# A change to a kernel

A Trainium2 kernel in raw Bass. Each change is traced through the code before it is run; then its result is given, and at the end why.

## The inputs

From the reference program:

~~~python
D_MODEL = 1024
BATCH = 1
SEQ = 512
DEPTH = 1
DEC_BATCH = 1
DEC_SEQ = 64
PAST_LEN = 256
CHUNK = 64
GLA_HEADS = 4
GLA_DK = 64
GLA_DV = 128
GLA_LOWRANK = 16
GLA_TAU = 16.0
GLA_BLOCK = 16
ATT_HEADS = 8
ATT_KV_HEADS = 2
ATT_HD = 64
IDX_HEADS = 4
IDX_DIM = 64
TOPK_MAX = 256
D_FF = 2816
EPS = 1e-6
GLA_QK = GLA_HEADS * GLA_DK
GLA_V = GLA_HEADS * GLA_DV
ATT_Q = ATT_HEADS * ATT_HD
ATT_KV = ATT_KV_HEADS * ATT_HD
MIX_WIDTH = GLA_V + ATT_Q
IN_WIDTH = 2 * GLA_QK + GLA_V + GLA_LOWRANK + GLA_V + ATT_Q + 2 * ATT_KV + IDX_HEADS * IDX_DIM + IDX_DIM + IDX_HEADS
kernel_name = 'hybrid_gla_dsa_macaron_stream_step'
_drawn_inputs = setup_inputs
def setup_inputs(seed: int = 0) -> dict:
    key = jax.random.key(seed)
    ks = iter(jax.random.split(key, 40))
    f32 = jnp.float32
    def nrm(shape, scale):
        return jax.random.normal(next(ks), shape, f32) * scale
    def gain(shape):
        return 1.0 + 0.02 * jax.random.normal(next(ks), shape, f32)
    D = D_MODEL
    return {
        'x_prompt': nrm((BATCH, SEQ, D), 1.0),
        'x_sample': nrm((DEC_BATCH, DEC_SEQ, D), 1.0),
        'c_prompt': nrm((BATCH, D), 1.0),
        'c_sample': nrm((DEC_BATCH, D), 1.0),
        'cache_k': nrm((DEPTH, DEC_BATCH, PAST_LEN, ATT_KV_HEADS, ATT_HD), 1.0),
        'cache_v': nrm((DEPTH, DEC_BATCH, PAST_LEN, ATT_KV_HEADS, ATT_HD), 1.0),
        'cache_idx_k': nrm((DEPTH, DEC_BATCH, PAST_LEN, IDX_DIM), 1.0),
        'state_gla': nrm((DEPTH, DEC_BATCH, GLA_HEADS, GLA_DK, GLA_DV), 0.5),
        'w_ada': nrm((DEPTH, D, 9 * D), 0.5 * D ** -0.5),
        'b_ada': nrm((DEPTH, 9 * D), 0.02),
        'g_ffn1': gain((DEPTH, D)),
        'w1_gate': nrm((DEPTH, D, D_FF), D ** -0.5),
        'w1_up': nrm((DEPTH, D, D_FF), D ** -0.5),
        'w1_down': nrm((DEPTH, D_FF, D), D_FF ** -0.5),
        'g_mix': gain((DEPTH, D)),
        'w_in': nrm((DEPTH, D, IN_WIDTH), D ** -0.5),
        'w_a2': nrm((DEPTH, GLA_LOWRANK, GLA_QK), GLA_LOWRANK ** -0.5),
        'b_a': nrm((DEPTH, GLA_QK), 0.1),
        'g_gla': gain((DEPTH, GLA_DV)),
        'g_q': gain((DEPTH, ATT_HD)),
        'g_k': gain((DEPTH, ATT_HD)),
        'w_out': nrm((DEPTH, MIX_WIDTH, D), MIX_WIDTH ** -0.5),
        'g_ffn2': gain((DEPTH, D)),
        'w2_gate': nrm((DEPTH, D, D_FF), D ** -0.5),
        'w2_up': nrm((DEPTH, D, D_FF), D ** -0.5),
        'w2_down': nrm((DEPTH, D_FF, D), D_FF ** -0.5),
        'g_out': gain((DEPTH, D)),
    }
def setup_inputs(seed=0):
    import zlib
    import numpy as np
    out = dict(_drawn_inputs(seed))
    spreads = {}
    factors = {'cache_k': 23.844,
     'state_gla': 3.783,
     'g_ffn1': 8.0,
     'g_gla': 179.603,
     'g_q': 200.0,
     'g_k': 25.048,
     'g_ffn2': 22.531,
     'g_out': 21.742,
     'cache_v': 8.0,
     'cache_idx_k': 6.005}
    for name, (base, spread) in spreads.items():
        noise = np.random.default_rng([zlib.crc32(name.encode()), seed]).standard_normal(out[name].shape)
        drawn = base * np.exp(spread * noise) if base else spread * noise
        out[name] = __import__('jax').numpy.asarray(drawn.astype(out[name].dtype))
    for name, factor in factors.items():
        out[name] = (out[name] * factor).astype(out[name].dtype)
    return out
~~~

## The kernel

This version passes the check below. Parts that the changes do not touch are left out, as marked.

~~~python
from contextlib import ExitStack
import numpy as np
import concourse.bass as bass
from concourse import mybir
ALU = mybir.AluOpType
ACT = mybir.ActivationFunctionType
F32 = mybir.dt.float32
F32R = mybir.dt.float32r
I32 = mybir.dt.int32
P = 128
D = 1024
KD = D // P
DFF = 2816
NF = DFF // P
NPROMPT = 512
NSAMPLE = 64
T = NPROMPT + NSAMPLE
HALF = T // 2
PAST = 256
LSAMPLE = PAST + NSAMPLE
CREDIT = 2
LAG = 4
SPARE = 2
GLA_HEADS, GLA_DK, GLA_DV, LOWRANK, GBLOCK = 4, 64, 128, 16, 16
TAU = 16.0
HEADS, KV_HEADS, HD = 8, 2, 64
PER_KV = HEADS // KV_HEADS
IDX_HEADS = 4
EPS = 1e-6
TOPK_PROMPT = min(256, NPROMPT // 4)
TOPK_SAMPLE = min(256, LSAMPLE // 4)
INADMISSIBLE = -3.0e38
TAKEN = -3.4e38
DROPPED = -1.0e30
IQ, IK, GA, AK, AV, AQ, GR, GQ, GK, GV = 0, 2, 3, 4, 5, 6, 10, 14, 16, 18
NZ = 22
BESIDE = (9 * KD - 2 * KD) // 2
MIXER_LOADS = 16 * 7
DOWN_PARTS = ((0, 6), (6, 5), (11, 6), (17, 5))
TILES = [(P * i, P, P * (i + 1), TOPK_PROMPT // 8) for i in range(4)] + [(NPROMPT, NSAMPLE, LSAMPLE, TOPK_SAMPLE // 8)]
SAMPLE = 4
ATTENTION_ORDER = (0, SAMPLE, 1, 2, 3)
CONST_AT = {}
# ... lines 44 to 46 left out
NCONST = sum(w for _, w in CONST_AT.values())
FAR = 1.0e30
FARTHEST = 3.4e38
def program(nc, I, O):
    with ExitStack() as ctx:
# ... lines 52 to 116 left out
        after = at[0]
# ... lines 118 to 124 left out
        v_tok = place("v_tok", [P, 2, 4 * GLA_DV])
        k_tok = place("k_tok", [P, 2 * P])
        k_block = place("k_block", [P, 8, 2 * P])
        attn = place("attn", [P, 2, GLA_HEADS, P])
        assert at[0] <= g_at
        k_dec = place("k_dec", [P, 2, T], F32, offset=cond_at)
# ... lines 131 to 134 left out
        def c(name, rows=P):
            a, w = CONST_AT[name]
            return const[0:rows, a:a + w]
        ident = c("ident")
# ... lines 139 to 145 left out
        acc = ctx.enter_context(nc.psum_tensor("acc", [P, 4, 512], F32))
        aux = ctx.enter_context(nc.psum_tensor("aux", [P, 4, 512], F32))
        def sem(name):
            return ctx.enter_context(nc.semaphore(name))
        def accumulator(b):
            return acc[:, 2 * b:2 * b + 2, 0:HALF]
# ... lines 152 to 159 left out
        def halves(ap):
            return ap.rearrange("p (a n) -> p a n", a=2)
# ... lines 162 to 182 left out
        qk_sq, qk_ss, qk_rms, qk_rstd, qk_wide, qk_ready, keys_joined = (
            sem(n) for n in ("qk_sq", "qk_ss", "qk_rms", "qk_rstd", "qk_wide", "qk_ready", "keys_joined"))
        v_turned, v_ready = sem("v_turned"), sem("v_ready")
        tok_made, tok_ready, block_ready, attn_made, attn_ready, u_made, s_ready, inter_made, o_ready, s_first = (
            sem(n) for n in ("tok_made", "tok_ready", "block_ready", "attn_made", "attn_ready", "u_made",
                             "s_ready", "inter_made", "o_ready", "s_first"))
        o_within, attn_zero, q_zero, q_apart = sem("o_within"), sem("attn_zero"), sem("q_zero"), sem("q_apart")
        gla_sq, gla_ss, gla_rms, gla_rstd, gla_wide, gla_scaled, gla_done = (
# ... lines 191 to 196 left out
        Y_POOL, Y_VECTOR = (1, 3, 6), (0, 2, 4, 5, 7)
# ... lines 198 to 200 left out
        SLOTS = len(TILES) * HEADS
        STEPS = T // GBLOCK
        PAIRS = SLOTS // 2
        BESIDE_Z = 12
        FIRST_UNIT = 14
        MIX_ORDER = (4, 5, 6, 7, 0, 1, 2, 3)
        def gla_steps(p):
            first = 10 + 5 * min(p - BESIDE_Z - 1, 2) + 4 * max(p - BESIDE_Z - 3, 0)
            if p == BESIDE_Z:
                return list(range(10))
            return list(range(first, first + (5 if p < BESIDE_Z + 3 else 4))) if p < PAIRS else []
        def pair_of(unit, quarter):
            place_in_order = 4 * (unit - FIRST_UNIT) + quarter - 4
            return (place_in_order // 2, place_in_order % 2) if place_in_order >= 0 else (-1, place_in_order % 2)
# ... lines 215 to 218 left out
        def state_slot(n):
            return (n + n // (NPROMPT // GBLOCK)) % 9
        def first_free(n):
            return n - 7 + n // (NPROMPT // GBLOCK)
# ... lines 223 to 304 left out
        def _(pool):
# ... lines 306 to 341 left out
            paired(Z0 + NZ, 2)
            pool.wait_ge(z_ready, NZ + SPARE)
            pool.wait_ge(split, WOUT + 2 + CREDIT)
            pool.memset(attn[:, :, :, :], 0.0).then_inc(attn_zero, 1)
            pool.wait_ge(attn_zero, 1)
            pool.wait_ge(mixer_in, MIXER_LOADS)
            for i, (t0, nt, _, _) in enumerate(TILES):
                for half in range(nt // (4 * GBLOCK)):
                    blocks = slice(4 * half, 4 * half + 4)
                    pool.wait_ge(tok_ready, i + 1)
                    if i:
                        pool.wait_ge(u_made, 8 * i - 4 + 4 * half)
                    pool.tensor_tensor(
                        k_block[0:nt, blocks, :],
                        k_tok[0:nt, :].rearrange("p (o n) -> p o n", o=1).to_broadcast([nt, 4, 2 * P]),
                        c("block", nt)[:, blocks].rearrange("p (n o) -> p n o", o=1).to_broadcast([nt, 4, 2 * P]),
                        ALU.mult).then_inc(block_ready, 1)
            paired(WOUT + 2, KD)
            ahead(FFN2, DOWN2, 0)
            pool.wait_ge(rstd_ready, 8)
            for n, k in enumerate(Y_POOL):
                pool.wait_ge(y_gained, n + 1)
                pool.tensor_tensor(y[:, k, :], y[:, k, :], rstd[:, :], ALU.mult).then_inc(y_pool_ready, 1)
        @block.scalar
        def _(act):
# ... lines 367 to 444 left out
            def z_pair(i):
                for j in range(2):
                    round_unit(i * 16 + (8 * Z0 + 32), i * 2 + (Z0 + 2 + j), j)
                    act.wait_ge(used, i * 2 + (Z0 + j + 1 + CREDIT))
                    act.activation(halves(z[:, bass.ds(i * 2 + j, 1), :].rearrange("p o n -> p (o n)")), accumulator(j),
                                   ACT.Copy).then_inc(z_ready, 1)
# ... lines 451 to 494 left out
            def exponential(m):
                g, kv, r = m // HEADS, m % 2, m // 2 % PER_KV
                _, nq, nk, _ = TILES[tile_of(m // 2)]
                act.wait_ge(s_biased, m + 1)
                if g >= 2 and m % HEADS == 0:
                    act.wait_ge(inverse_ready, g - 1)
                head = PER_KV * kv + r
                act.activation(prob(m)[0:nq, 0:nk], prob(m)[0:nq, 0:nk], ACT.Exp, scale=-1.0,
                               bias=least[0:nq, m % 4:m % 4 + 1],
                               accum_out=sums[0:nq, g % 2, head:head + 1]).then_inc(p_exp, 1)
            def turned(m):
                _, nq, nk, _ = TILES[tile_of(m // 2)]
                act.wait_ge(pT_made, m + 1)
                if m >= 4:
                    act.wait_ge(pv_made, m // 2 - 1)
                full, rest = nk // P, nk % P
                src = aux[:, 3, :].rearrange("p (n q) -> p n q", n=4)
                if rest:
                    act.activation(probs_t[0:rest, m % 4, full, 0:nq], src[0:rest, full, 0:nq], ACT.Copy)
                act.activation(probs_t[:, m % 4, 0:full, 0:nq], src[:, 0:full, 0:nq], ACT.Copy).then_inc(pT_ready, 1)
# ... lines 515 to 521 left out
            def pair_begun(p):
                if turned_group(p) is not None:
                    inverse_copied(turned_group(p))
                if 2 <= p < PAIRS + 2:
                    turned(2 * p - 3)
                if p < PAIRS:
                    exponential(2 * p)
            def pair_ended(p):
                if 1 <= p < PAIRS + 1:
                    turned(2 * p - 2)
                if p < PAIRS:
                    exponential(2 * p + 1)
            def between(u, q):
                if (u, q) == (4, 0):
                    index_weights()
                m = 8 * (u - 4) + 2 * q - 2
                if 0 <= m < 4 * IDX_HEADS:
                    positive_logits(m)
                    positive_logits(m + 1)
                if (u, q) == (6, 3):
                    log_decay()
                if (u, q) == (8, 2):
                    values_by_token()
                if (u, q) == (10, 0):
                    decay_factors()
                if (u, q) == (11, 2):
                    qk_root()
                if (u, q) == (19, 3):
                    queries_apart()
                p, half = pair_of(u, q)
                if 0 <= p < BESIDE_Z:
                    if half == 0:
                        pair_begun(p)
                    else:
                        pair_ended(p)
                if p == BESIDE_Z:
                    turned(2 * p - 3 + half)
            with act.Fori(0, 2) as i:
                z_pair(i)
            for u in range(4, NZ):
# ... lines 562 to 565 left out
                act.activation(halves(z[:, u, :]), accumulator(u % 2),
                               ACT.Silu if GR <= u < GR + 4 else ACT.Copy).then_inc(z_ready, 1)
                between(u, 3)
            def turned_tile(i):
                _, nt, _, _ = TILES[i]
                act.wait_ge(tok_made, i + 1)
                if i >= 2:
                    act.wait_ge(inter_made, 8 * (i - 1))
                if i:
                    act.wait_ge(block_ready, 2 * i)
                act.activation(v_tok[0:nt, i % 2, :], acc[0:nt, 0, :], ACT.Copy)
                act.activation(k_tok[0:nt, :], acc[0:nt, 1, 0:2 * P], ACT.Copy).then_inc(tok_ready, 1)
            def gla_out(i):
                t0, nt, _, _ = TILES[i]
                act.wait_ge(inter_made, min(8 * (i + 1), STEPS))
                act.activation(z[:, GV:GV + 4, t0:t0 + nt], acc[:, 2, :].rearrange("p (h n) -> p h n", h=4)[:, :, 0:nt],
                               ACT.Copy).then_inc(o_ready, 1)
            def gla_step(n):
                i, b = n // 8, n % 8
                if b == 2 and 1 <= i <= SAMPLE:
                    gla_out(i - 1)
                if b == 4 and i < SAMPLE:
                    turned_tile(i + 1)
                if n == STEPS + 2:
                    gla_out(SAMPLE)
                if (b == 6 and i) or n == STEPS + 3:
                    gla_root(i - 1 if n < STEPS + 3 else SAMPLE)
            def gla_root(t):
                t0, nt, _, _ = TILES[t]
                sums_of = acc[0:4, 1, 2 * P:2 * P + nt] if t < SAMPLE else aux[0:4, 0, 0:nt]
                act.wait_ge(gla_ss, t + 1)
                act.activation(rstd[0:4, t0:t0 + nt], sums_of, ACT.Sqrt, bias=eps[0:4, :], scale=1.0 / GLA_DV).then_inc(gla_rms, 1)
            turned_tile(0)
            for p in range(BESIDE_Z, PAIRS + 2):
                steps_here = gla_steps(p)
                if p == BESIDE_Z:
                    for n in steps_here[0:6]:
                        gla_step(n)
                    exponential(2 * p)
                    exponential(2 * p + 1)
                    for n in steps_here[6:]:
                        gla_step(n)
                else:
                    for q in range(4):
                        if q == 0:
                            pair_begun(p)
                        if q == 2:
                            pair_ended(p)
                        for n in steps_here[q:q + 1] + (steps_here[4:5] if q == 3 else []):
                            gla_step(n)
            act.wait_ge(att_ready, len(TILES))
            for k in range(4, KD):
                act.activation(h_hi[:, k, :], z[:, AQ + k - 4, :], ACT.Copy).then_inc(mix_rounded, 1)
            act.wait_ge(gla_done, len(TILES))
            for k in range(GLA_HEADS):
                act.activation(h_hi[:, k, :], z[:, GV + k, :], ACT.Copy).then_inc(mix_rounded, 1)
            with act.Fori(0, KD // 2) as i:
                for s in range(2):
# ... lines 624 to 631 left out
        def _(pe):
# ... lines 633 to 719 left out
            def z_pair(i):
                for j in range(2):
                    pe.wait_ge(z_ready, i * 2 + (j - 1 + SPARE))
                    product(i * 2 + (Z0 + j), j, j, h_hi, h_lo, range(KD))
# ... lines 724 to 772 left out
            def pair_scores(p):
                ti, r = tile_of(p), p % PER_KV
                t0, nq, nk, _ = TILES[ti]
                if p:
                    pe.wait_ge(s_biased, 2 * p)
                else:
                    pe.wait_ge(qk_ready, 5)
                if ti == SAMPLE and r == 0:
                    pe.wait_ge(keys_joined, 1)
                for kv in range(KV_HEADS):
                    rows = slice(HD * kv, HD * kv + HD)
                    keys = kT_sample[rows, :] if ti == SAMPLE else z[rows, AK, 0:nk]
                    pe.matmul(aux[0:nq, kv, 0:nk], z[rows, AQ + r, t0:t0 + nq], keys, start=True, stop=True).then_inc(s_made, 1)
            def turn(m):
                _, nq, nk, _ = TILES[tile_of(m // 2)]
                pe.wait_ge(p_exp, m + 1)
                if m:
                    pe.wait_ge(pT_ready, m)
                if m >= HEADS - 1:
                    pe.wait_ge(inverse_kept, (m + 1) // HEADS)
                for n in range(-(-nk // P)):
                    w = min(P, nk - P * n)
                    ins = pe.transpose(aux[0:w, 3, P * n:P * n + nq], prob(m)[0:nq, P * n:P * n + w], ident[0:nq, 0:nq])
                ins.then_inc(pT_made, 1)
            def weigh(p):
                ti, r = tile_of(p), p % PER_KV
                _, nq, nk, _ = TILES[ti]
                v = v_sample if ti == SAMPLE else v_prompt
                pe.wait_ge(pT_ready, 2 * p + 2)
                if r == 0 and p:
                    pe.wait_ge(att_ready, p // PER_KV)
                last = -(-nk // P) - 1
                for n in range(last + 1):
                    w = min(P, nk - P * n)
                    for kv in range(KV_HEADS):
                        rows = slice(HD * kv, HD * kv + HD)
                        ins = pe.matmul(aux[rows, 2, P * r:P * r + nq], v[0:w, n, rows], probs_t[0:w, (2 * p + kv) % 4, n, 0:nq],
                                        start=(n == 0), stop=(n == last), skip_group_check=True)
                ins.then_inc(pv_made, 1)
# ... lines 812 to 819 left out
            def pair_begun(p):
                if turned_group(p) is not None:
                    turn_inverse(turned_group(p))
                if 2 <= p < PAIRS + 2:
                    turn(2 * p - 3)
            def pair_ended(p):
                if 2 <= p < PAIRS + 2:
                    weigh(p - 2)
                if 1 <= p < PAIRS + 1:
                    turn(2 * p - 2)
                if p + 1 < PAIRS:
                    pair_scores(p + 1)
            def between(u, q):
                if (u, q) == (4, 0):
                    index_weights()
                m = 8 * (u - 4) + 2 * q - 2
                if 0 <= m < 4 * IDX_HEADS:
                    logits(m)
                    logits(m + 1)
                if u == 6 and q >= 2:
                    decay_inputs(q - 2)
                if (u, q) == (8, 2):
                    values_by_token()
                if (u, q) == (11, 2):
                    qk_sums()
                j = 4 * (u - 13) + q
                if 0 <= j < 5:
                    qk_spread_out(j)
                p, half = pair_of(u, q)
                if p < 0 and (u, q) == (FIRST_UNIT, 3):
                    pair_scores(0)
                if 0 <= p < BESIDE_Z:
                    if half == 0:
                        pair_begun(p)
                    else:
                        pair_ended(p)
                if p == BESIDE_Z:
                    if half == 0:
                        turn(2 * p - 3)
                    else:
                        weigh(p - 2)
                        turn(2 * p - 2)
            for u in range(4, NZ):
                pe.wait_ge(z_ready, u - 1 + SPARE)
                pe.wait_ge(split, Z0 + u + 1 + CREDIT)
# ... lines 865 to 871 left out
                    if q == 3:
                        ins.then_inc(used, 1)
                    between(u, q)
            def turn_tile(i):
                t0, nt, _, _ = TILES[i]
                if i:
                    pe.wait_ge(attn_ready, i)
                if i >= 3:
                    pe.wait_ge(gla_scaled, i - 2)
                for h in range(GLA_HEADS):
                    pe.transpose(acc[0:nt, 0, P * h:P * h + P], z[:, GV + h, t0:t0 + nt], ident)
                for j in range(2):
                    ins = pe.transpose(acc[0:nt, 1, P * j:P * j + P], z[:, GK + j, t0:t0 + nt], ident)
                ins.then_inc(tok_made, 1)
            def tile_scores(i):
                t0, nt, _, _ = TILES[i]
                pe.wait_ge(tok_ready, i + 1)
                for h in range(GLA_HEADS):
                    rows = slice(GLA_DK * (h % 2), GLA_DK * (h % 2) + GLA_DK)
                    ins = pe.matmul(acc[0:nt, h % 2, P * (h // 2):P * (h // 2) + nt], k_dec[rows, h // 2, t0:t0 + nt],
                                    z[rows, GQ + h // 2, t0:t0 + nt], start=True, stop=True)
                ins.then_inc(attn_made, 1)
            def addition(n):
                i, b = n // 8, n % 8
                _, nt, _, _ = TILES[i]
                pe.wait_ge(block_ready, 2 * i + b // 4 + 1)
                if n:
                    pe.wait_ge(s_ready, n)
                for h in range(GLA_HEADS):
                    rows = slice(GLA_DK * (h % 2), GLA_DK * (h % 2) + GLA_DK)
                    ins = pe.matmul(acc[rows, 3, P * (h // 2):P * (h // 2) + P], k_block[0:nt, b, GLA_DK * h:GLA_DK * (h + 1)],
                                    v_tok[0:nt, i % 2, P * h:P * h + P], start=True, stop=True)
                ins.then_inc(u_made, 1)
            def within(i):
                _, nt, _, _ = TILES[i]
                pe.wait_ge(attn_ready, i + 1)
                if i:
                    pe.wait_ge(o_ready, i)
                for h in range(GLA_HEADS):
                    at_h = P * h
                    ins = pe.matmul(acc[:, 2, at_h:at_h + nt], v_tok[0:nt, i % 2, P * h:P * h + P],
                                    attn[0:nt, i % 2, h, 0:nt], start=(h == 0), stop=False, skip_group_check=True)
                if nt < P:
                    ins.then_inc(o_within, 1)
                    pe.wait_ge(o_within, 1)
            def from_state(n):
                i, b = n // 8, n % 8
                t0 = TILES[i][0] + GBLOCK * b
                if n % (NPROMPT // GBLOCK) == 0:
                    pe.wait_ge(s_first, 1 + n // (NPROMPT // GBLOCK))
                else:
                    pe.wait_ge(s_ready, n)
                pe.wait_ge(q_zero, 2)
                pe.wait_ge(q_apart, 2)
                for j in range(2):
                    out = acc[:, 2, 2 * P * j:2 * P * (j + 1)].rearrange("p (r t) -> p r t", r=2)[:, :, GBLOCK * b:GBLOCK * (b + 1)]
                    ins = pe.matmul(out, state[:, j, state_slot(n), :], q_half[:, j, :, t0:t0 + GBLOCK],
                                    start=False, stop=(j == 1 and (b == 7 or n == STEPS - 1)), skip_group_check=True)
                ins.then_inc(inter_made, 1)
            def gla_addition(n):
                if n < STEPS:
                    addition(n)
            def tile_mean_square(i):
                t0, nt, _, _ = TILES[i]
                pe.wait_ge(gla_sq, i + 1)
                if i == SAMPLE:
                    pe.wait_ge(s_biased, SLOTS)
                elif i + 2 < len(TILES):
                    pe.wait_ge(tok_ready, i + 3)
                else:
                    pe.wait_ge(attn_ready, len(TILES))
                sums_of = acc[0:4, 1, 2 * P:2 * P + nt] if i < SAMPLE else aux[0:4, 0, 0:nt]
                for h in range(GLA_HEADS):
                    ins = pe.matmul(sums_of, gla_sum[:, h, :], q_half[:, h // 2, h % 2, t0:t0 + nt],
                                    start=(h == 0), stop=(h == GLA_HEADS - 1))
                ins.then_inc(gla_ss, 1)
            def gla_spread_out(i):
                t0, nt, _, _ = TILES[i]
                pe.wait_ge(gla_rstd, i + 1)
                if i < 3:
                    pe.wait_ge(attn_ready, i + 3)
                    out = acc[:, 0, :]
                else:
# ... lines 955 to 959 left out
            def gla_step(n):
                i, b = n // 8, n % 8
                if b == 2 and n < STEPS:
                    within(i)
                if 2 <= n < STEPS + 2:
                    from_state(n - 2)
                if b == 3 and i < SAMPLE:
                    turn_tile(i + 1)
                if (b == 5 and i) or n == STEPS + 3:
                    tile_mean_square(i - 1 if n < STEPS + 3 else SAMPLE)
                if b == 1 and i >= 2 and n < STEPS:
                    gla_spread_out(i - 2)
                if b == 7 and i < SAMPLE:
                    if i:
                        pe.wait_ge(gla_rms, i)
                    tile_scores(i + 1)
            pe.wait_ge(gla_in_ready, 2)
            pe.wait_ge(z_ready, NZ + SPARE)
            turn_tile(0)
            tile_scores(0)
            for p in range(BESIDE_Z, PAIRS + 2):
                steps_here = gla_steps(p)
                if p == BESIDE_Z:
                    for n in steps_here:
                        gla_addition(n)
                        gla_step(n)
                        if n == 6:
                            pair_scores(p + 1)
                else:
                    for q in range(4):
                        if q == 0:
                            pair_begun(p)
                        if q == 1:
                            weigh(p - 2)
                        if q == 2 and p < PAIRS + 1:
                            turn(2 * p - 2)
                        if q == 3 and p + 1 < PAIRS:
                            pair_scores(p + 1)
                        for n in steps_here[q:q + 1] + (steps_here[4:5] if q == 3 else []):
                            gla_addition(n)
                            gla_step(n)
                if p == PAIRS:
                    gla_spread_out(3)
            gla_spread_out(SAMPLE)
            pe.wait_ge(gla_scaled, 3)
            pe.wait_ge(gla_rms, 4)
            pe.wait_ge(attn_ready, len(TILES))
            pe.wait_ge(o_ready, len(TILES))
            pe.wait_ge(s_ready, STEPS)
            product_pair(WOUT, mix_ready, 0, MIX_ORDER)
            with pe.Fori(1, KD // 2) as i:
# ... lines 1011 to 1016 left out
        def _(vec):
# ... lines 1018 to 1190 left out
            def top_eight(i):
                _, nq, nk, _ = TILES[i]
                n = i - 1
                if taken[0]:
                    vec.wait_ge(top_taken, taken[0])
                vec.max(top[0:nq, n, :], score[0:nq, n, 0:nk]).then_inc(top_found, 1)
                taken[0] += 1
                vec.wait_ge(top_found, taken[0])
                vec.match_replace(score[0:nq, n, 0:nk], top[0:nq, n, :], score[0:nq, n, 0:nk], TAKEN).then_inc(top_taken, 1)
# ... lines 1200 to 1234 left out
            def gla_inputs():
                vec.wait_ge(exp_ready, 4)
                vec.wait_ge(z_ready, GV + SPARE)
                for j in range(2):
                    mark(vec.scalar_tensor_tensor(z[:, GQ + j, :], z[:, GQ + j, :], GLA_DK ** -0.5, exp_q[:, j, :], ALU.mult, ALU.mult))
                    mark(vec.tensor_tensor(k_dec[:, j, :], z[:, GK + j, :], exp_k[:, j, :], ALU.mult))
                    vec.wait_ge(vec_step, steps[0])
                    vec.tensor_tensor(z[:, GK + j, :], z[:, GK + j, :], exp_end[:, j, :], ALU.mult).then_inc(gla_in_ready, 1)
                vec.wait_ge(gla_in_ready, 2)
                mark(vec.memset(state[:, :, 0, :], 0.0))
                vec.wait_ge(vec_step, steps[0])
                vec.sem_inc(s_first, 1)
            def selection(i):
                _, nq, nk, _ = TILES[i]
                vec.wait_ge(top_taken, taken[0])
                first_dist = 384 - (P * i if i != SAMPLE else PAST)
                settle(vec.tensor_scalar(score[0:nq, i - 1, 0:nk], score[0:nq, i - 1, 0:nk], 0.5 * (INADMISSIBLE + TAKEN), FAR,
                                         ALU.is_gt, ALU.mult))
                settle(vec.tensor_tensor(score[0:nq, i - 1, 0:nk], score[0:nq, i - 1, 0:nk],
                                         c("dist", nq)[:, first_dist:first_dist + nk], ALU.add))
            def tile_mask(i):
                _, nt, _, _ = TILES[i]
                vec.wait_ge(attn_made, i + 1)
                if i >= 2:
                    vec.wait_ge(inter_made, 8 * (i - 1))
                mask = c("causal", nt)[:, 0:nt].bitcast(I32).rearrange("p (o n) -> p o n", o=1).to_broadcast([nt, 2, nt])
                for r in range(2):
                    ins = vec.copy_predicated(attn[0:nt, i % 2, r:4:2, 0:nt], mask,
                                              acc[0:nt, r, 0:2 * P].rearrange("p (h n) -> p h n", h=2)[:, :, 0:nt])
                ins.then_inc(attn_ready, 1)
            def new_state(n):
                if n == NPROMPT // GBLOCK:
                    vec.wait_ge(inter_made, first_free(n))
                    settle(vec.tensor_copy(state[:, :, state_slot(n), :], state_in[:, :, :]))
                    vec.sem_inc(s_first, 1)
                elif n:
                    vec.wait_ge(s_ready, n)
                vec.wait_ge(u_made, n + 1)
                if first_free(n) > 0:
                    vec.wait_ge(inter_made, first_free(n))
                old, new = state_slot(n), (state_slot(n) + 1) % 9
                for j in range(2):
                    ins = vec.scalar_tensor_tensor(state[:, j, new, :], state[:, j, old, :], etot[:, j, n:n + 1],
                                                   acc[:, 3, P * j:P * j + P], ALU.mult, ALU.add)
                ins.then_inc(s_ready, 1)
            def gla_step(n):
                if n == 0:
                    vec.wait_ge(attn_zero, 1)
                    tile_mask(0)
                if n < STEPS:
                    new_state(n)
                if (n % 8 == 4 and n >= 8) or n == STEPS + 3:
                    tile_squares(n // 8 - 1 if n < STEPS + 3 else SAMPLE)
                if n % 8 == 7 and n // 8 < SAMPLE:
                    tile_mask(n // 8 + 1)
                if n % 8 == 7 and n >= 8:
                    gla_inverse(n // 8 - 1)
                if n % 8 == 1 and 16 < n < STEPS:
                    gla_finish(n // 8 - 2)
# ... lines 1294 to 1298 left out
            def gla_inverse(t):
                t0, nt, _, _ = TILES[t]
                vec.wait_ge(gla_rms, t + 1)
                vec.reciprocal(rstd[0:4, t0:t0 + nt], rstd[0:4, t0:t0 + nt]).then_inc(gla_rstd, 1)
            def gla_finish(t):
                t0, nt, _, _ = TILES[t]
                wide_root = acc[:, 0, :] if t < 3 else aux[:, 1 if t == 3 else 0, :]
                o = z[:, GV:GV + 4, t0:t0 + nt]
                vec.wait_ge(gla_wide, t + 1)
                vec.scalar_tensor_tensor(o, o, gain_gla, wide_root.rearrange("p (h n) -> p h n", h=4)[:, :, 0:nt],
                                         ALU.mult, ALU.mult).then_inc(gla_scaled, 1)
                vec.wait_ge(gla_scaled, t + 1)
                vec.tensor_tensor(o, o, z[:, GR:GR + 4, t0:t0 + nt], ALU.mult).then_inc(gla_done, 1)
            def far_scores(m):
                ti, kv, r = tile_of(m // 2), m % 2, m // 2 % PER_KV
                _, nq, nk, _ = TILES[ti]
                far = bias0[0:nq, 0:nk] if ti == 0 else score[0:nq, ti - 1, 0:nk]
                vec.wait_ge(s_made, m + 1)
                if m >= 4:
                    vec.wait_ge(pT_made, m - 3)
                vec.tensor_tensor_reduce(prob(m)[0:nq, 0:nk], aux[0:nq, kv, 0:nk], far, 2.0 ** -(PER_KV * kv + r + 1), FARTHEST,
                                         ALU.add, ALU.min, least[0:nq, m % 4:m % 4 + 1]).then_inc(s_biased, 1)
            def inverse_rows(g):
                _, nq, _, _ = TILES[ATTENTION_ORDER[g]]
                vec.wait_ge(p_exp, HEADS * (g + 1))
                if g:
                    vec.wait_ge(inverse_turned, g)
                settle(vec.reciprocal(inverse[0:nq, :], sums[0:nq, g % 2, :]))
                wide_inverse = inverse[0:nq, :].rearrange("p (k r) -> p r k", k=KV_HEADS)
                vec.tensor_copy(inverse_row[0:nq, :, :, :],
                                wide_inverse.rearrange("p r (k o) -> p r k o", o=1).to_broadcast([nq, PER_KV, KV_HEADS, HD])
                                ).then_inc(inverse_ready, 1)
            def attended(g):
                t0, nq, _, _ = TILES[ATTENTION_ORDER[g]]
                vec.wait_ge(pv_made, PER_KV * (g + 1))
                vec.wait_ge(inverse_kept, g + 1)
                vec.tensor_tensor(z[:, AQ:AQ + 4, t0:t0 + nq], aux[:, 2, :].rearrange("p (r q) -> p r q", r=4)[:, :, 0:nq],
                                  inverse_t[:, :, 0:nq], ALU.mult).then_inc(att_ready, 1)
            selection(SAMPLE)
            for p in range(BESIDE_Z):
# ... lines 1339 to 1343 left out
                    attended((p - 6) // PER_KV)
                if p < 6:
                    top_eight(1)
                    top_eight(2 + p % 2)
                if p == 5:
                    selection(1)
                if p == 6:
                    gla_inputs()
                if p == 7:
                    top_eight(2)
                    top_eight(3)
                if p >= 8:
                    top_eight(2 + p % 2)
                    top_eight(3 - p % 2)
                    top_eight(2 + p % 2)
            for p in range(BESIDE_Z, PAIRS + 1):
                steps_here = gla_steps(p)
                if p == BESIDE_Z:
                    for n in steps_here[0:6]:
                        gla_step(n)
                        top_eight(2)
                        top_eight(3)
                    selection(2)
                    far_scores(2 * p)
                    far_scores(2 * p + 1)
                    inverse_rows(p // PER_KV - 1)
                    for n in steps_here[6:]:
                        gla_step(n)
                    selection(3)
                else:
                    for q in range(5):
                        if q < 2 and p < PAIRS:
                            far_scores(2 * p + q)
                        if q == 2 and p % PER_KV == 0:
                            inverse_rows(p // PER_KV - 1)
                        if q == 1 and p >= 14 and (p - 6) % PER_KV == 0:
                            attended((p - 6) // PER_KV)
                        for n in steps_here[q:q + 1]:
                            gla_step(n)
            gla_inverse(SAMPLE)
            gla_finish(3)
            attended(4)
# ... lines 1386 to 1410 left out
def constants():
    p = np.arange(P)
    out = np.zeros((P, NCONST), np.float32)
    def put(name, value, rows=P):
# ... lines 1415 to 1419 left out
    put("carry", np.tile(np.arange(T) % GBLOCK != 0, (P, 1)))
# ... lines 1421 to 1433 left out
INPUTS = {
# ... lines 1435 to 1440 left out
OUTPUTS = {"yT": (P, KD, T), "kT": (P, T), "vT": (P, T), "ikT": (HD, T), "state_prompt": (P, 2, GLA_DV),
           "state_sample": (P, 2, GLA_DV)}
def laid_out(v):
# ... lines 1444 to 1458 left out
    out["small"] = np.stack([np.tile(v["g_q"][0], 2), np.tile(v["g_k"][0], 2), v["g_gla"][0],
# ... lines 1460 to 1481 left out
def kernel(**inputs):
# ... lines 1483 to 1485 left out
    given = {n: nc.dram_tensor(f"{n}_in", shape, F32, kind="ExternalInput").ap() for n, shape in INPUTS.items()}
    made = {n: nc.dram_tensor(f"{n}_out", shape, F32, kind="ExternalOutput").ap() for n, shape in OUTPUTS.items()}
# ... lines 1488 to 1492 left out
    first, second = (r[n].transpose(1, 0, 2).reshape(1, 1, GLA_HEADS, GLA_DK, GLA_DV)
                     for n in ("state_prompt_out", "state_sample_out"))
# ... lines 1495 to 1498 left out
~~~

## The check

Each version is built for the chip and then run in the instruction-level simulator with its race detector on. The run must end, and the outputs must be finite and agree with the reference within bounds. A version can fail by a data race, a semaphore race, a deadlock, NaN or inf, wrong values, a read of memory that it has not written, or a refusal by the build. The simulator fills memory that was never written with NaN and refuses most reads of bytes that still belong to an earlier tile.

## Change 1, to the kernel above

~~~diff
--- before.py
+++ after.py
@@ -183,8 +183,8 @@
         qk_sq, qk_ss, qk_rms, qk_rstd, qk_wide, qk_ready, keys_joined = (
             sem(n) for n in ("qk_sq", "qk_ss", "qk_rms", "qk_rstd", "qk_wide", "qk_ready", "keys_joined"))
         v_turned, v_ready = sem("v_turned"), sem("v_ready")
-        tok_made, tok_ready, block_ready, attn_made, attn_ready, u_made, s_ready, inter_made, o_ready, s_first = (
-            sem(n) for n in ("tok_made", "tok_ready", "block_ready", "attn_made", "attn_ready", "u_made",
+        v_made, v_kept, k_made, tok_ready, block_ready, attn_even, attn_made, attn_ready, u_made, s_ready, inter_made, o_ready, s_first = (
+            sem(n) for n in ("v_made", "v_kept", "k_made", "tok_ready", "block_ready", "attn_even", "attn_made", "attn_ready", "u_made",
                              "s_ready", "inter_made", "o_ready", "s_first"))
         o_within, attn_zero, q_zero, q_apart = sem("o_within"), sem("attn_zero"), sem("q_zero"), sem("q_apart")
         gla_sq, gla_ss, gla_rms, gla_rstd, gla_wide, gla_scaled, gla_done = (
@@ -205,10 +205,9 @@
         FIRST_UNIT = 14
         MIX_ORDER = (4, 5, 6, 7, 0, 1, 2, 3)
         def gla_steps(p):
-            first = 10 + 5 * min(p - BESIDE_Z - 1, 2) + 4 * max(p - BESIDE_Z - 3, 0)
-            if p == BESIDE_Z:
-                return list(range(10))
-            return list(range(first, first + (5 if p < BESIDE_Z + 3 else 4))) if p < PAIRS else []
+            return list(range(5 * (p - BESIDE_Z), 5 * (p - BESIDE_Z) + 5)) if p < PAIRS else []
+        def addition_place(n):
+            return acc[:, 1 + n // 2 % 2 * 2, 2 * P * (n % 2):2 * P * (n % 2 + 1)]
         def pair_of(unit, quarter):
             place_in_order = 4 * (unit - FIRST_UNIT) + quarter - 4
             return (place_in_order // 2, place_in_order % 2) if place_in_order >= 0 else (-1, place_in_order % 2)
@@ -350,7 +349,7 @@
                     blocks = slice(4 * half, 4 * half + 4)
                     pool.wait_ge(tok_ready, i + 1)
                     if i:
-                        pool.wait_ge(u_made, 8 * i - 4 + 4 * half)
+                        pool.wait_ge(u_made, 4 * i - 2 + 2 * half)
                     pool.tensor_tensor(
                         k_block[0:nt, blocks, :],
                         k_tok[0:nt, :].rearrange("p (o n) -> p o n", o=1).to_broadcast([nt, 4, 2 * P]),
@@ -554,8 +553,6 @@
                         pair_begun(p)
                     else:
                         pair_ended(p)
-                if p == BESIDE_Z:
-                    turned(2 * p - 3 + half)
             with act.Fori(0, 2) as i:
                 z_pair(i)
             for u in range(4, NZ):
@@ -566,15 +563,18 @@
                 act.activation(halves(z[:, u, :]), accumulator(u % 2),
                                ACT.Silu if GR <= u < GR + 4 else ACT.Copy).then_inc(z_ready, 1)
                 between(u, 3)
-            def turned_tile(i):
+            def kept_values(i):
                 _, nt, _, _ = TILES[i]
-                act.wait_ge(tok_made, i + 1)
+                act.wait_ge(v_made, i + 1)
                 if i >= 2:
                     act.wait_ge(inter_made, 8 * (i - 1))
+                act.activation(v_tok[0:nt, i % 2, :], acc[0:nt, 0, :], ACT.Copy).then_inc(v_kept, 1)
+            def kept_keys(i):
+                _, nt, _, _ = TILES[i]
+                act.wait_ge(k_made, i + 1)
                 if i:
                     act.wait_ge(block_ready, 2 * i)
-                act.activation(v_tok[0:nt, i % 2, :], acc[0:nt, 0, :], ACT.Copy)
-                act.activation(k_tok[0:nt, :], acc[0:nt, 1, 0:2 * P], ACT.Copy).then_inc(tok_ready, 1)
+                act.activation(k_tok[0:nt, :], acc[0:nt, 0, 0:2 * P], ACT.Copy).then_inc(tok_ready, 1)
             def gla_out(i):
                 t0, nt, _, _ = TILES[i]
                 act.wait_ge(inter_made, min(8 * (i + 1), STEPS))
@@ -584,34 +584,35 @@
                 i, b = n // 8, n % 8
                 if b == 2 and 1 <= i <= SAMPLE:
                     gla_out(i - 1)
+                if b == 3 and i < SAMPLE:
+                    kept_values(i + 1)
                 if b == 4 and i < SAMPLE:
-                    turned_tile(i + 1)
+                    kept_keys(i + 1)
                 if n == STEPS + 2:
                     gla_out(SAMPLE)
                 if (b == 6 and i) or n == STEPS + 3:
                     gla_root(i - 1 if n < STEPS + 3 else SAMPLE)
             def gla_root(t):
                 t0, nt, _, _ = TILES[t]
-                sums_of = acc[0:4, 1, 2 * P:2 * P + nt] if t < SAMPLE else aux[0:4, 0, 0:nt]
+                sums_of = acc[0:4, 0, 0:nt] if t < SAMPLE else aux[0:4, 0, 0:nt]
                 act.wait_ge(gla_ss, t + 1)
                 act.activation(rstd[0:4, t0:t0 + nt], sums_of, ACT.Sqrt, bias=eps[0:4, :], scale=1.0 / GLA_DV).then_inc(gla_rms, 1)
-            turned_tile(0)
+            kept_values(0)
             for p in range(BESIDE_Z, PAIRS + 2):
                 steps_here = gla_steps(p)
                 if p == BESIDE_Z:
-                    for n in steps_here[0:6]:
-                        gla_step(n)
-                    exponential(2 * p)
-                    exponential(2 * p + 1)
-                    for n in steps_here[6:]:
+                    pair_begun(p)
+                    kept_keys(0)
+                    pair_ended(p)
+                    for n in steps_here:
                         gla_step(n)
                 else:
-                    for q in range(4):
+                    for q in range(5):
                         if q == 0:
                             pair_begun(p)
                         if q == 2:
                             pair_ended(p)
-                        for n in steps_here[q:q + 1] + (steps_here[4:5] if q == 3 else []):
+                        for n in steps_here[q:q + 1]:
                             gla_step(n)
             act.wait_ge(att_ready, len(TILES))
             for k in range(4, KD):
@@ -853,12 +854,6 @@
                         pair_begun(p)
                     else:
                         pair_ended(p)
-                if p == BESIDE_Z:
-                    if half == 0:
-                        turn(2 * p - 3)
-                    else:
-                        weigh(p - 2)
-                        turn(2 * p - 2)
             for u in range(4, NZ):
                 pe.wait_ge(z_ready, u - 1 + SPARE)
                 pe.wait_ge(split, Z0 + u + 1 + CREDIT)
@@ -872,35 +867,44 @@
                     if q == 3:
                         ins.then_inc(used, 1)
                     between(u, q)
-            def turn_tile(i):
+            def turn_values(i):
                 t0, nt, _, _ = TILES[i]
                 if i:
                     pe.wait_ge(attn_ready, i)
                 if i >= 3:
                     pe.wait_ge(gla_scaled, i - 2)
                 for h in range(GLA_HEADS):
-                    pe.transpose(acc[0:nt, 0, P * h:P * h + P], z[:, GV + h, t0:t0 + nt], ident)
+                    ins = pe.transpose(acc[0:nt, 0, P * h:P * h + P], z[:, GV + h, t0:t0 + nt], ident)
+                ins.then_inc(v_made, 1)
+            def turn_keys(i):
+                t0, nt, _, _ = TILES[i]
+                pe.wait_ge(v_kept, i + 1)
                 for j in range(2):
-                    ins = pe.transpose(acc[0:nt, 1, P * j:P * j + P], z[:, GK + j, t0:t0 + nt], ident)
-                ins.then_inc(tok_made, 1)
+                    ins = pe.transpose(acc[0:nt, 0, P * j:P * j + P], z[:, GK + j, t0:t0 + nt], ident)
+                ins.then_inc(k_made, 1)
             def tile_scores(i):
                 t0, nt, _, _ = TILES[i]
                 pe.wait_ge(tok_ready, i + 1)
-                for h in range(GLA_HEADS):
-                    rows = slice(GLA_DK * (h % 2), GLA_DK * (h % 2) + GLA_DK)
-                    ins = pe.matmul(acc[0:nt, h % 2, P * (h // 2):P * (h // 2) + nt], k_dec[rows, h // 2, t0:t0 + nt],
-                                    z[rows, GQ + h // 2, t0:t0 + nt], start=True, stop=True)
-                ins.then_inc(attn_made, 1)
-            def addition(n):
-                i, b = n // 8, n % 8
+                for r in range(2):
+                    if r:
+                        pe.wait_ge(attn_even, i + 1)
+                    rows = slice(GLA_DK * r, GLA_DK * r + GLA_DK)
+                    for h in (r, r + 2):
+                        ins = pe.matmul(acc[0:nt, 0, P * h:P * h + nt], k_dec[rows, h // 2, t0:t0 + nt],
+                                        z[rows, GQ + h // 2, t0:t0 + nt], start=True, stop=True)
+                    ins.then_inc(attn_made if r else attn_even, 1)
+            def additions(n):
+                i = n // 8
                 _, nt, _, _ = TILES[i]
-                pe.wait_ge(block_ready, 2 * i + b // 4 + 1)
-                if n:
-                    pe.wait_ge(s_ready, n)
-                for h in range(GLA_HEADS):
-                    rows = slice(GLA_DK * (h % 2), GLA_DK * (h % 2) + GLA_DK)
-                    ins = pe.matmul(acc[rows, 3, P * (h // 2):P * (h // 2) + P], k_block[0:nt, b, GLA_DK * h:GLA_DK * (h + 1)],
-                                    v_tok[0:nt, i % 2, P * h:P * h + P], start=True, stop=True)
+                pe.wait_ge(block_ready, 2 * i + n % 8 // 4 + 1)
+                if n >= 4:
+                    pe.wait_ge(s_ready, n - 2)
+                for b in (n % 8, n % 8 + 1):
+                    for h in range(GLA_HEADS):
+                        rows = slice(GLA_DK * (h % 2), GLA_DK * (h % 2) + GLA_DK)
+                        ins = pe.matmul(addition_place(b)[rows, P * (h // 2):P * (h // 2) + P],
+                                        k_block[0:nt, b, GLA_DK * h:GLA_DK * (h + 1)],
+                                        v_tok[0:nt, i % 2, P * h:P * h + P], start=True, stop=True)
                 ins.then_inc(u_made, 1)
             def within(i):
                 _, nt, _, _ = TILES[i]
@@ -929,8 +933,8 @@
                                     start=False, stop=(j == 1 and (b == 7 or n == STEPS - 1)), skip_group_check=True)
                 ins.then_inc(inter_made, 1)
             def gla_addition(n):
-                if n < STEPS:
-                    addition(n)
+                if n < STEPS and n % 2 == 0:
+                    additions(n)
             def tile_mean_square(i):
                 t0, nt, _, _ = TILES[i]
                 pe.wait_ge(gla_sq, i + 1)
@@ -940,7 +944,8 @@
                     pe.wait_ge(tok_ready, i + 3)
                 else:
                     pe.wait_ge(attn_ready, len(TILES))
-                sums_of = acc[0:4, 1, 2 * P:2 * P + nt] if i < SAMPLE else aux[0:4, 0, 0:nt]
+                    pe.wait_ge(gla_scaled, i)
+                sums_of = acc[0:4, 0, 0:nt] if i < SAMPLE else aux[0:4, 0, 0:nt]
                 for h in range(GLA_HEADS):
                     ins = pe.matmul(sums_of, gla_sum[:, h, :], q_half[:, h // 2, h % 2, t0:t0 + nt],
                                     start=(h == 0), stop=(h == GLA_HEADS - 1))
@@ -964,7 +969,9 @@
                 if 2 <= n < STEPS + 2:
                     from_state(n - 2)
                 if b == 3 and i < SAMPLE:
-                    turn_tile(i + 1)
+                    turn_values(i + 1)
+                if b == 4 and i < SAMPLE:
+                    turn_keys(i + 1)
                 if (b == 5 and i) or n == STEPS + 3:
                     tile_mean_square(i - 1 if n < STEPS + 3 else SAMPLE)
                 if b == 1 and i >= 2 and n < STEPS:
@@ -975,18 +982,19 @@
                     tile_scores(i + 1)
             pe.wait_ge(gla_in_ready, 2)
             pe.wait_ge(z_ready, NZ + SPARE)
-            turn_tile(0)
-            tile_scores(0)
+            turn_values(0)
             for p in range(BESIDE_Z, PAIRS + 2):
                 steps_here = gla_steps(p)
                 if p == BESIDE_Z:
+                    pair_begun(p)
+                    turn_keys(0)
+                    pair_ended(p)
+                    tile_scores(0)
                     for n in steps_here:
                         gla_addition(n)
                         gla_step(n)
-                        if n == 6:
-                            pair_scores(p + 1)
                 else:
-                    for q in range(4):
+                    for q in range(5):
                         if q == 0:
                             pair_begun(p)
                         if q == 1:
@@ -995,7 +1003,7 @@
                             turn(2 * p - 2)
                         if q == 3 and p + 1 < PAIRS:
                             pair_scores(p + 1)
-                        for n in steps_here[q:q + 1] + (steps_here[4:5] if q == 3 else []):
+                        for n in steps_here[q:q + 1]:
                             gla_addition(n)
                             gla_step(n)
                 if p == PAIRS:
@@ -1257,11 +1265,9 @@
                 vec.wait_ge(attn_made, i + 1)
                 if i >= 2:
                     vec.wait_ge(inter_made, 8 * (i - 1))
-                mask = c("causal", nt)[:, 0:nt].bitcast(I32).rearrange("p (o n) -> p o n", o=1).to_broadcast([nt, 2, nt])
-                for r in range(2):
-                    ins = vec.copy_predicated(attn[0:nt, i % 2, r:4:2, 0:nt], mask,
-                                              acc[0:nt, r, 0:2 * P].rearrange("p (h n) -> p h n", h=2)[:, :, 0:nt])
-                ins.then_inc(attn_ready, 1)
+                mask = c("causal", nt)[:, 0:nt].bitcast(I32).rearrange("p (o n) -> p o n", o=1).to_broadcast([nt, GLA_HEADS, nt])
+                vec.copy_predicated(attn[0:nt, i % 2, :, 0:nt], mask,
+                                    acc[0:nt, 0, :].rearrange("p (h n) -> p h n", h=4)[:, :, 0:nt]).then_inc(attn_ready, 1)
             def new_state(n):
                 if n == NPROMPT // GBLOCK:
                     vec.wait_ge(inter_made, first_free(n))
@@ -1269,13 +1275,13 @@
                     vec.sem_inc(s_first, 1)
                 elif n:
                     vec.wait_ge(s_ready, n)
-                vec.wait_ge(u_made, n + 1)
+                vec.wait_ge(u_made, n // 2 + 1)
                 if first_free(n) > 0:
                     vec.wait_ge(inter_made, first_free(n))
                 old, new = state_slot(n), (state_slot(n) + 1) % 9
                 for j in range(2):
                     ins = vec.scalar_tensor_tensor(state[:, j, new, :], state[:, j, old, :], etot[:, j, n:n + 1],
-                                                   acc[:, 3, P * j:P * j + P], ALU.mult, ALU.add)
+                                                   addition_place(n)[:, P * j:P * j + P], ALU.mult, ALU.add)
                 ins.then_inc(s_ready, 1)
             def gla_step(n):
                 if n == 0:
@@ -1344,42 +1350,34 @@
                     attended((p - 6) // PER_KV)
                 if p < 6:
                     top_eight(1)
-                    top_eight(2 + p % 2)
+                    top_eight(2)
+                    top_eight(3)
                 if p == 5:
                     selection(1)
                 if p == 6:
                     gla_inputs()
-                if p == 7:
+                if p >= 7:
                     top_eight(2)
                     top_eight(3)
-                if p >= 8:
-                    top_eight(2 + p % 2)
-                    top_eight(3 - p % 2)
-                    top_eight(2 + p % 2)
+                    top_eight(2)
+                    top_eight(3)
+            selection(2)
             for p in range(BESIDE_Z, PAIRS + 1):
                 steps_here = gla_steps(p)
                 if p == BESIDE_Z:
-                    for n in steps_here[0:6]:
-                        gla_step(n)
-                        top_eight(2)
-                        top_eight(3)
-                    selection(2)
                     far_scores(2 * p)
                     far_scores(2 * p + 1)
-                    inverse_rows(p // PER_KV - 1)
-                    for n in steps_here[6:]:
+                for q in range(5):
+                    if q < 2 and BESIDE_Z < p < PAIRS:
+                        far_scores(2 * p + q)
+                    if q == 2 and p % PER_KV == 0:
+                        inverse_rows(p // PER_KV - 1)
+                    if q == 1 and p >= 14 and (p - 6) % PER_KV == 0:
+                        attended((p - 6) // PER_KV)
+                    for n in steps_here[q:q + 1]:
                         gla_step(n)
+                if p == BESIDE_Z:
                     selection(3)
-                else:
-                    for q in range(5):
-                        if q < 2 and p < PAIRS:
-                            far_scores(2 * p + q)
-                        if q == 2 and p % PER_KV == 0:
-                            inverse_rows(p // PER_KV - 1)
-                        if q == 1 and p >= 14 and (p - 6) % PER_KV == 0:
-                            attended((p - 6) // PER_KV)
-                        for n in steps_here[q:q + 1]:
-                            gla_step(n)
             gla_inverse(SAMPLE)
             gla_finish(3)
             attended(4)
~~~

### Trace

1. Hunks in order.
 - Semaphores: `tok_made` goes; `v_made`, `v_kept`, `k_made`, `attn_even` come.
 - `gla_steps`: five steps per pair. `addition_place` puts additions in acc banks 1 and 3.
 - Pool: `u_made` thresholds halved.
 - Act: the p=12 branch of `between` goes; `turned_tile` splits into `kept_values` and `kept_keys`, both from bank 0; `gla_root` reads bank 0; new order at p=12.
 - PE: `turn_values`, `turn_keys`, `tile_scores` in bank 0 in two phases, `additions` in pairs, `tile_mean_square` in bank 0 with a `gla_scaled` wait, new loop.
 - Vec: one `copy_predicated`, `new_state` indices, `top_eight` schedule, place of `selection(2)`.

2. Step coverage. p=12 gives 0..4, p=13 gives 5..9, p=19 gives 35..39. STEPS is 576/16 = 36 and the last needed n is STEPS+3 = 39. All three engines loop over q in range(5), so a fifth step is never dropped. Covered once each.

3. Addition banks. n=0,1 use bank 1, columns 0..255 and 256..511; n=2,3 use bank 3; n=4,5 use bank 1 again. Can PE overwrite unread sums? `if n >= 4: pe.wait_ge(s_ready, n - 2)`: at n=4, s_ready 2 means `new_state(0)` and `(1)` are done, exactly the bank's readers. At n=34, s_ready 32 covers states 30 and 31, also in bank 1's pair place. For n=0 and 2 the earlier tenant is the accumulators, covered by `pe.wait_ge(z_ready, NZ + SPARE)`. Vector reads one bank while PE writes the other, so there is no collision.

4. `u_made` values. `new_state(n)` waits n//2+1: n=0 needs 1, n=1 needs 1, n=35 needs 18, and 18 pairs are issued. Pool tile 1: half 0 waits 2 (additions 0 and 2 read blocks 0..3), half 1 waits 4. Tile 4 waits 14: the first half of tile 3 is additions 24 and 26, counts 13 and 14. Each even pair stays in one half, so `block_ready` 2i + n%8//4 + 1 serves both blocks; n=32 needs 9, and pool issues 2+2+2+2+1 = 9.

5. Bank 0 tenancy, tile 0. `turn_values(0)` writes, `kept_values(0)` reads and raises `v_kept`; `turn_keys(0)` waits `v_kept` 1; `tile_scores(0)` waits `tok_ready` 1, raised by `kept_keys(0)`. Next, `turn_values(1)` at n=3 waits `attn_ready` 1. The chain is closed.

6. Bank 0 with sums and roots. At n=13 `tile_mean_square(0)` waits `tok_ready` 3, after `kept_keys(2)` (n=12); `gla_root(0)` at n=14; `tile_scores(2)` at n=15 waits `gla_rms` 1. At n=17 `gla_spread_out(0)` waits `attn_ready` 3, and `turn_values(3)` at n=19 waits `gla_scaled` 1. At n=27 tile 4 waits `gla_scaled` 2. Last: spread-out(2) at n=33, then the sums of tile 3 at n=37 would land on it; the new `pe.wait_ge(gla_scaled, i)` asks 3. The output product afterwards waits `gla_scaled` 3, `gla_rms` 4 and `s_ready` 36, covering banks 0 and 1.

7. Do the score matmuls collide in bank 0? Even heads use rows 0..63 and odd heads rows 64..127, two row tiles in one bank. The Trainium skill's PSUM page says such writes collide unless software orders them. `pe.wait_ge(attn_even, i + 1)` before r=1 waits on the increment attached to the last even matmul (h=2), and matmuls complete in order. Each matmul has start=True and no later accumulation, so cleared bits cost nothing. Additions differ only in column tile, which is allowed. The sample tile's K=64 additions start after s_ready 30, when the bank is idle.

8. Mask. Head h now sits at P*h, and `attn[0:nt, i % 2, :, 0:nt]` reads `(h n)` with h=4: same head order. The mask broadcasts to [nt, 4, nt]; int32 mask and one PSUM input are as before. For nt=64 only columns 0..63 per head are written and read.

9. Token buffers. `v_tok` slot i%2 is rewritten after inter_made 8(i-1); that from_state follows all additions and `within` of tile i-2 on PE. `k_tok` is rewritten after `block_ready` 2i. PE readers of `v_tok` already passed `v_kept`. These are sound.

10. p=12 attention order. The old `between` did turn(21), weigh(10), turn(22) and act's turned(21), turned(22). Now PE does `turn_values(0)`, turn(21), `turn_keys(0)`, weigh(10), turn(22), pair_scores(13), `tile_scores(0)`. Act: values, turned(21), exponential(24), `kept_keys(0)`, turned(22), exponential(25). Turn(21) needs p_exp 22, long done. Exponential(24) needs s_biased 25: vec far_scores(24) needs s_made 25 (pair_scores(12), at p=11) and pT_made 21. Exponential(25) needs far_scores(25), pT_made 22, from turn(21). pair_scores(13) needs s_biased 26. No cycle. `turned_group` is not printed; each group had to be turned without p=12 before, so a new call there should add nothing.

11. Later deadlock candidates. p=14: PE q1 weigh(12) needs att_ready 3; vec step 10 before `attended(2)` needs u_made 6, additions(10), PE q0, ahead of the weigh. p=18: step 30 likewise at PE q0; `tile_scores(4)` at n=31 follows weigh(16), whose att_ready 4 vec gives before its own step 31. p=16: act step 20 needs `k_made` 4 from PE step 20, whose v_kept 4 came at p=15. p=19: n=37 needs gla_sq 4 (vec 36); vec n=39 needs o_ready 5 and gla_rms 4, both act n=38, which need PE n=37; PE n=39 needs s_biased 40 (vec q1) and gla_sq 5. All resolve.

12. Top-k counts. Old tile 2: 3+1+6+6 = 16; old tile 3: 3+1+6+6 = 16. New: 6 in p<6 plus 2 in each of p=7..11, so 16 each. Tile 1 is unchanged. `selection(2)` precedes far_scores(24), which is tile 2; `selection(3)` precedes p=16. Earlier reads of tile 3's score begin at p=0 rather than p=1; its producers are partly left out, but they belong to work before `selection(SAMPLE)` on the same queue as far as printed. `inverse_rows(2)` at p=12, q=2 waits p_exp 24, met, and precedes exponential(32)'s inverse_ready 3.

13. Resources. Three semaphores more net; the total cannot be formed. No printed line still uses `tok_made`. No SBUF or PSUM growth.

14. Weighing. No fault was found. The riskiest new access is the set of tenants sharing acc bank 0, especially two row tiles of scores; `pe.wait_ge(attn_even, i + 1)` and `pe.wait_ge(gla_scaled, i)` close it. The residual risk is in unprinted lines. The forecast is that the version should pass.

Verdict before the run: it passes the check (chance of passing: 87 in 100).

### Result

The version passed the check. It also gave the right result on a Trainium2 chip.

## Why change 1 passed

A near version deadlocked:

~~~text
DeadlockException: Deadlock detected!
simulate(): machine quiescent with 46 timeline(s) still parked — deadlock:
  core 0 I-1565: parked on SemWait { wait: SyncWait { sync_type: semaphore, id: 194, ant_name: Some("s_biased"), wait_mode: sem_ge_imm, wait_value: Some(26), wait_reg: None }, receive_overhead_ns: 8 }
  core 0 I-4450: parked on SemWait { wait: SyncWait { sync_type: semaphore, id: 194, ant_name: Some("s_biased"), wait_mode: sem_ge_imm, wait_value: Some(26), wait_reg: None }, receive_overhead_ns: 29 }
[cut]
~~~

From that version to this one (the hunks that bear on the fault; 2 others are left out):

~~~diff
--- before.py
+++ after.py
@@ -1362,6 +1365,9 @@
             for p in range(BESIDE_Z, PAIRS + 1):
                 steps_here = gla_steps(p)
+                if p == BESIDE_Z:
+                    far_scores(2 * p)
+                    far_scores(2 * p + 1)
                 for q in range(5):
-                    if q < 2 and p < PAIRS:
+                    if q < 2 and BESIDE_Z < p < PAIRS:
                         far_scores(2 * p + q)
                     if q == 2 and p % PER_KV == 0:
~~~

The place most easily broken is the start of p=12. PE's `pair_ended(p)` runs `pair_scores(13)`, with `pe.wait_ge(s_biased, 2 * p)` = 26, before `tile_scores(0)`. Increment 26 comes from `far_scores(25)`. Vector's `gla_step(0)` runs `tile_mask(0)`, which waits for `attn_made` 1 from `tile_scores(0)`.

This version issues `far_scores(2 * p)` and `far_scores(2 * p + 1)` before the q loop. PE therefore gets 26, issues `tile_scores(0)`, and the mask wait is met.

The near version called `far_scores(24)` at q=0, then `gla_step(0)`, and left `far_scores(25)` to q=1. Vector waited for `attn_made` 1 while PE waited for `s_biased` 26. The message shows I-1565 and I-4450 both parked on that value, likely `pair_scores(13)` and Act's `exponential(25)`.

The deciding rule comes from the code: each queue stops at an unmet wait, so an increment placed behind that wait cannot serve the engine it depends on. In the kernel before the change, `tile_scores(0)` preceded the p loop and `pair_scores(p + 1)` came only after step 6, which protected the same waits.

The `attn_even` wait answers a separate rule on the PSUM page of the Trainium skill: two row tiles must not write one bank together. The deadlock message says nothing about it.

The trace in hindsight. The forecast was right. Step 10 came nearest to deciding it: it lists PE's p=12 order and "pair_scores(13) needs s_biased 26". It then closes with "No cycle" without placing `far_scores(25)` against `tile_mask(0)` on the vector queue, the one order that matters; step 11 starts at p=14. Step 3 is false in "also in bank 1's pair place": for n=34, 34//2%2 is 1, so `addition_place` gives bank 3, as for 30 and 31. The wait still covers it. Step 10 guessed about the unprinted `turned_group`, and step 12 leaned on left-out producers of tile 3's score. The pass settles both for the outcome, as well as the semaphore total that step 13 could not form.

To carry over. When one engine's work is moved ahead of a hand-over, as `pair_scores(13)` was put ahead of `tile_scores(0)`, list the partner engine's queue too, and check that every increment the moved wait needs is issued before the partner waits on that hand-over.
